# A change to a kernel

A Trainium2 kernel in raw Bass. Each change is traced through the code before it is run; then its result is given, and at the end why.

## The inputs

From the reference program:

~~~python
D_MODEL = 1024
BATCH = 1
SEQ = 512
DEPTH = 2
DEC_BATCH = 8
DEC_SEQ = 16
PAST_LEN = 256
CHUNK = 64
WINDOW = 128
WINDOW_CHUNKS = WINDOW // CHUNK
H_A = 8
KV_A = 2
G_A = H_A // KV_A
HD_A = 64
H_B = 8
Q_LORA = 384
KV_LORA = 256
NOPE_B = 64
ROPE_B = 32
HALF_B = ROPE_B // 2
V_B = 64
ROPE_THETA = 10000.0
N_BUCKETS = 32
MAX_DISTANCE = 128
D_FF = int(math.ceil(8 * D_MODEL / 3 / 256)) * 256
EPS = 1e-6
QBLOCK = 128
NEG = -1e30
SPLITS = [H_A * HD_A, KV_A * HD_A, KV_A * HD_A, Q_LORA, KV_LORA, ROPE_B, D_MODEL, D_MODEL]
D_IN = sum(SPLITS)
SPLIT_IDX = [int(i) for i in np.cumsum(SPLITS)[:-1]]
kernel_name = 'hybrid_swa_sink_mla_streaming_step'
_drawn_inputs = setup_inputs
def setup_inputs(seed: int = 0) -> dict:
    key = jax.random.key(seed)
    ks = jax.random.split(key, 24)
    def nrm(i, shape, scale):
        return jax.random.normal(ks[i], shape, jnp.float32) * scale
    wrows = min(WINDOW, PAST_LEN)
    return {
        'x_prompt': nrm(0, (BATCH, SEQ, D_MODEL), 1.0),
        'x_sample': nrm(1, (DEC_BATCH, DEC_SEQ, D_MODEL), 1.0),
        'cache_a_k': nrm(2, (DEPTH, DEC_BATCH, wrows, KV_A, HD_A), 1.0),
        'cache_a_v': nrm(3, (DEPTH, DEC_BATCH, wrows, KV_A, HD_A), 1.0),
        'cache_b_ckv': nrm(4, (DEPTH, DEC_BATCH, PAST_LEN, KV_LORA), 1.0),
        'cache_b_kpe': nrm(5, (DEPTH, DEC_BATCH, PAST_LEN, ROPE_B), 1.0),
        'rel_table': nrm(6, (N_BUCKETS, H_A), 0.5),
        'g_mix': 1.0 + nrm(7, (DEPTH, D_MODEL), 0.01),
        'w_in': nrm(8, (DEPTH, D_MODEL, D_IN), D_MODEL ** -0.5),
        'sink_a': nrm(9, (DEPTH, H_A), 0.5),
        'g_cq': 1.0 + nrm(10, (DEPTH, Q_LORA), 0.01),
        'w_uq': nrm(11, (DEPTH, Q_LORA, H_B * (NOPE_B + ROPE_B)), Q_LORA ** -0.5),
        'g_ckv': 1.0 + nrm(12, (DEPTH, KV_LORA), 0.01),
        'w_ukv': nrm(13, (DEPTH, KV_LORA, H_B * (NOPE_B + V_B)), KV_LORA ** -0.5),
        'w_oa': nrm(14, (DEPTH, H_A * HD_A, D_MODEL), (H_A * HD_A) ** -0.5),
        'w_ob': nrm(15, (DEPTH, H_B * V_B, D_MODEL), (H_B * V_B) ** -0.5),
        'w_out': nrm(16, (DEPTH, D_MODEL, D_MODEL), D_MODEL ** -0.5),
        'g_ffn': 1.0 + nrm(17, (DEPTH, D_MODEL), 0.01),
        'w_gate': nrm(18, (DEPTH, D_MODEL, D_FF), D_MODEL ** -0.5),
        'w_up': nrm(19, (DEPTH, D_MODEL, D_FF), D_MODEL ** -0.5),
        'w_down': nrm(20, (DEPTH, D_FF, D_MODEL), D_FF ** -0.5),
        'g_final': 1.0 + nrm(21, (D_MODEL,), 0.01),
    }
def setup_inputs(seed=0):
    import zlib
    import numpy as np
    out = dict(_drawn_inputs(seed))
    spreads = {}
    factors = {'g_mix': 5.52,
     'sink_a': 64.0,
     'g_cq': 8.0,
     'g_ckv': 5.74,
     'g_ffn': 5.419,
     'g_final': 30.078}
    for name, (base, spread) in spreads.items():
        noise = np.random.default_rng([zlib.crc32(name.encode()), seed]).standard_normal(out[name].shape)
        drawn = base * np.exp(spread * noise) if base else spread * noise
        out[name] = __import__('jax').numpy.asarray(drawn.astype(out[name].dtype))
    for name, factor in factors.items():
        out[name] = (out[name] * factor).astype(out[name].dtype)
    return out
~~~

## The kernel

This version passes the check below. Parts that the changes do not touch are left out, as marked.

~~~python
import math
from contextlib import ExitStack
import numpy as np
import concourse.bass as bass
from concourse import mybir
F32 = mybir.dt.float32
F32R = mybir.dt.float32r
ALU = mybir.AluOpType
ACT = mybir.ActivationFunctionType
AX = mybir.AxisListType
P = 128
D_MODEL, DEPTH = 1024, 2
SEQ, DEC_BATCH, DEC_SEQ, PAST = 512, 8, 16, 256
CHUNK, WINDOW = 64, 128
KV_A, G_A, HD_A = 2, 4, 64
H_B, NOPE, ROPE, V_B = 8, 64, 32, 64
Q_LORA, KV_LORA = 384, 256
D_FF = 2816
# ... lines 19 to 21 left out
T = SEQ + DEC_BATCH * DEC_SEQ
HALF = T // 2
KD = D_MODEL // P
KQ, KC = Q_LORA // P, KV_LORA // P
# ... lines 26 to 28 left out
SCALE_A, SCALE_B = HD_A**-0.5, QK_B**-0.5
SEEN = PAST - (PAST // CHUNK - 1) * CHUNK
KEYS_A = SEEN + DEC_SEQ
KEYS_B = PAST + DEC_SEQ
REL = 192
FF_PASSES = [8, 8, D_FF // P - 16]
N_IN = 12
GATES = 2 * KD
GATES_A = 1 + N_CHUNK // 2 + DEC_BATCH // 4
# ... lines 38 to 40 left out
UNIT_GB = UNIT_UKV + 2
UNIT_MERGE = UNIT_GB + GATES - GATES_A + 1
UNIT_OUT = UNIT_MERGE + KD
UNIT_FF = UNIT_OUT + KD
UNITS = UNIT_FF + sum(2 * n + KD for n in FF_PASSES)
# ... lines 46 to 49 left out
TILE_UV = TILE_UK + H_B // 2
TILE_MERGE = TILE_UV + N_QT
TILE_OUT = TILE_MERGE + 2 * KD
# ... lines 53 to 59 stand in the diff
O_SA, O_B = N_CHUNK, N_CHUNK + DEC_BATCH
O_SB = O_B + N_QT
O_GROUPS = O_SB + DEC_BATCH
# ... lines 63 to 75 left out
def gate_started(j):
    part = gate_part(j)
    return part[0] if part and part[1] == 0 else None
def gate_ended(j):
    part = gate_part(j)
# ... lines 81 to 87 left out
class Signal:
    def __init__(self, sem, per_layer, first=0):
        self.sem, self.per_layer, self.first, self.n, self.base = sem, per_layer, first, 0, None
    def layer(self, l):
        self.base, self.n = l * self.per_layer + self.first, 0
    def fire(self, ins):
# ... lines 94 to 99 stand in the diff
    def leave(self, times):
        assert self.n == self.at + self.each, (self.n - self.at, self.each)
        self.base, self.n = self.kept, self.at + self.each * times
    def done(self):
        assert self.n == self.per_layer, (self.n, self.per_layer)
def build(nc, io):
    with ExitStack() as ctx:
        base = (nc.sbuf_base + 31) // 32 * 32
        arena = [base]
        def at(name, shape, dt, offset):
            return nc.alloc_sbuf_tensor_at(name, shape, dt, offset=offset)
        def keep(name, shape, dt=F32):
            size = 4 * int(np.prod(shape[1:]))
            t = at(name, shape, dt, arena[0])
            arena[0] += (size + 31) // 32 * 32
            return t
        def sem(name):
            return ctx.enter_context(nc.semaphore(name))
        xT = keep("xT", [P, KD, T])
        h_hi, h_lo = keep("h_hi", [P, KD, T], F32R), keep("h_lo", [P, KD, T], F32R)
        w_raw = keep("w_raw", [P, 2, KD * P])
        w_hi, w_lo = keep("w_hi", [P, 2, KD * P], F32R), keep("w_lo", [P, 2, KD * P], F32R)
        ident, ones = keep("ident", [P, P]), keep("ones", [P, P])
        rope_cos, rope_sin, rope_sign = keep("rope_cos", [P, T]), keep("rope_sin", [P, T]), keep("rope_sign", [P, 1])
        rstd = keep("rstd", [P, T])
        rstd_off = arena[0]
        rstd_q, rstd_c = keep("rstd_q", [P, T]), keep("rstd_c", [P, T])
        sum_off = arena[0]
        sum_x, sum_c = keep("sum_x", [P, T]), keep("sum_c", [P, T])
        sq_off = arena[0]
        sq = keep("sq", [P, 2, T])
        bias_p, bias_s = keep("bias_p", [P, 4, WINDOW]), keep("bias_s", [P, KEYS_A])
        g_norm = keep("g_norm", [P, 2 * DEPTH + 1, KD])
        g_cq, g_ckv = keep("g_cq", [P, DEPTH, KQ]), keep("g_ckv", [P, DEPTH, KC])
        sink_p, sink_s = keep("sink_p", [P, DEPTH, 4]), keep("sink_s", [P, DEPTH, 1])
# ... lines 135 to 140 stand in the diff
        B0 = A0 + 8 * T * 4
        qB = at("qB", [P, H_B, T], F32, B0)
# ... lines 143 to 148 stand in the diff
        cvn = at("cvn", [DEC_SEQ, DEC_BATCH, KV_LORA], F32, B0)
        C0 = B0 + H_B * T * 4
        kB = at("kB", [QK_B, H_B, SEQ], F32, C0)
        cq_hi = at("cq_hi", [P, KQ, T], F32R, C0)
        cq_lo = at("cq_lo", [P, KQ, T], F32R, C0 + KQ * T * 4)
        cq_raw = at("cq_raw", [P, KQ, T], F32, A0 + 4 * T * 4)
# ... lines 155 to 179 left out
        end = I0 + 4 * KC * KEYS_B * 4
        assert end <= nc.sbuf_usable_end, (end, nc.sbuf_usable_end)
        mix_hi, mix_lo = at("mix_hi", [P, KD, T], F32R, A0), at("mix_lo", [P, KD, T], F32R, A0 + KD * T * 4)
# ... lines 183 to 188 stand in the diff
        rel_row = at("rel_row", [8, REL], F32, A0 + 64 + 4 * REL)
        acc = ctx.enter_context(nc.psum_tensor("acc", [P, 2, 2, 512], F32))
        psS = ctx.enter_context(nc.psum_tensor("psS", [P, 2, 512], F32))
        psU = ctx.enter_context(nc.psum_tensor("psU", [P, 2, 512], F32))
        psT, psO = psU[:, 0, :], psU[:, 1, :]
        bank = [psS[:, 0, :], psS[:, 1, :], psT, psO]
        const_loaded = sem("const_loaded")
        x_loaded = [sem(f"x_loaded{k}") for k in range(KD)]
        g_loaded = sem("g_norm_loaded")
        table_loaded = sem("table_loaded")
        consts_made = sem("consts_made")
        rel_done, rel_copied, rel_stored = sem("rel_done"), sem("rel_copied"), sem("rel_stored")
        bias_loaded = sem("bias_loaded")
        w_loaded = [sem("w_loaded0"), sem("w_loaded1")]
        s_w_hi, s_w_lo, w_started = sem("w_hi_made"), sem("w_lo_made"), sem("unit_started")
        acc_full, s_evac = sem("acc_full"), sem("evacuated")
        s_h, s_xsum, s_csum = sem("h_ready"), sem("xsum_ready"), sem("csum_ready")
        s_sq, s_warm = sem("squared"), sem("table_loaded_early")
        stat_done, s_sqrt = sem("stat_done"), sem("sqrt_done")
# ... lines 208 to 222 left out
        s_ohi, s_osplit = sem("o_hi_ready"), sem("o_split_ready")
        s_sig, s_mix, s_silu, s_act = sem("gate_tanh_done"), sem("mix_ready"), sem("silu_done"), sem("act_ready")
        gate_full, s_gate_evac = sem("gate_full"), sem("gate_evacuated")
# ... lines 226 to 231 stand in the diff
        def window_bank(s, g):
            return psS[:, g, :] if s == 0 else acc[:, 1, g, :]
        def score_bank(j):
            return psS[:, j % 2, :] if j % 4 < 2 else acc[:, 1, j % 2, :]
        def acc2(m):
            return acc[:, m % 2, :, 0:HALF]
        def two(ap):
            return ap.rearrange("p (a b) -> p a b", a=2)
        def free3(ap):
            return ap.rearrange("p (a b) -> p a b", b=P)
        def wait_alone(engine, sem_, value):
            engine.wait_ge(sem_, value)
            engine.sem_inc(waits_counted, 1)
        block = ctx.enter_context(nc.Block())
# ... lines 246 to 258 stand in the diff
                sp.dma_start(w_raw[:, slot, :], io["w"][n]).then_inc(w_loaded[slot], 16)
            def loads(l, first, count):
                with sp.Fori(0, count // 2) as i:
                    for s in range(2):
                        load(l * UNITS + i * 2 + (first + s), s)
            for n in range(2, AHEAD_RAW):
                load(n, n % 2)
            for name, t in (("g_cq", g_cq), ("g_ckv", g_ckv), ("sink_p", sink_p), ("sink_s", sink_s)):
                sp.dma_start(t[:, :, :], io[name]).then_inc(const_loaded, 16)
            sp.dma_start(ident[:, :], io["ident"]).then_inc(const_loaded, 16)
            for name, t in (("rope_cos", rope_cos), ("rope_sin", rope_sin), ("rope_sign", rope_sign)):
                sp.dma_start(t[:, :], io[name]).then_inc(const_loaded, 16)
            sp.wait_ge(rel_copied, 1)
            sp.dma_start(io["rel_rows"].rearrange("h (q r) -> h q r", r=REL),
                         rel_row[:, :].unsqueeze(1).to_broadcast([8, CHUNK, REL])).then_inc(rel_stored, 16)
            sp.wait_ge(rel_stored, 16)
            for h in range(8):
                bands = io["rel_rows"][h, CHUNK - 1:CHUNK - 1 + CHUNK * (REL - 1)].rearrange("(q r) -> q r", r=REL - 1)
                hh = h % 2
                sp.dma_start(bias_p[hh * CHUNK:(hh + 1) * CHUNK, h // 2, :], bands[:, 0:WINDOW]).then_inc(bias_loaded, 16)
# ... lines 279 to 285 stand in the diff
                sp.dma_start(va_c[0:SEEN, :, :], io["va_c"][l]).then_inc(acache_loaded, 16)
                loads(l, AHEAD_RAW + 4, N_IN - 6)
                def store_gate(g):
                    sp.wait_ge(s_sig, l * GATES + (g + 1))
                    sp.dma_start(io["gates"][l * GATES + g], gate[:, g % 2, :]).then_inc(gates_stored[g % 2], 16)
                for n in range(N_IN + 2, UNIT_UQ + 3):
# ... lines 292 to 294 left out
                    if n == N_IN + 6:
                        wait_alone(sp, s_kpe, l + 1)
                        sp.wait_ge(s_evac, l * TILES + (CREDIT + N_IN))
# ... lines 298 to 341 left out
                def gates_back(c):
# ... lines 343 to 346 left out
                    for q in range(2):
                        sp.wait_ge(gates_stored[q], l * (8 * GATES) + 16 * (c + 1))
                        sp.dma_start(tmp[2 * (c % 2) + q][:, :], io["gates"][l * GATES + (2 * c + q)]).then_inc(gates_in[c % 2], 16)
# ... lines 350 to 352 left out
                store_gate(GATES - 1)
                for c in range(2, KD):
# ... lines 355 to 385 stand in the diff
            sqr, sqt = Signal(s_sq, 5 + 2 * KD, KD), Signal(s_sqrt, 4)
            def high(l, k, i=None, each=0):
                slot, pair = k % 2, k // 2
                loaded = l * (16 * UNITS // 2) + 16 * (pair + 1)
                used = l * UNITS + k
                if i is not None:
                    loaded, used = loaded + i * (8 * each), used + i * each
                act.wait_ge(w_loaded[slot], loaded)
# ... lines 394 to 411 stand in the diff
            def exps(l, j, parts, width, src, with_sink):
                act.wait_ge(s_maxed, l * JOBS + (j + 1))
# ... lines 414 to 469 left out
            def jobs(l, first, last, exp, turn, out, lead):
                exp(l, first)
                for j in range(first, last):
# ... lines 473 to 483 left out
                    if gate_started(j) is not None:
                        high(l, gate_unit(gate_started(j)) + 1)
# ... lines 486 to 515 stand in the diff
                        act.activation(vwin[:, 4 * r:4 * r + 4, :], free3(bank[r]), ACT.Copy).then_inc(s_vprep_c, 1)
                    else:
                        act.activation(va_c[SEEN:KEYS_A, 4 * (r - 2):4 * (r - 1), :], free3(bank[r])[0:DEC_SEQ],
                                       ACT.Copy).then_inc(s_vprep_c, 1)
# ... lines 520 to 522 left out
                for t, (u, block_) in enumerate(UQ_AT):
                    if block_ == 0:
                        high(l, UNIT_UQ + u + 1)
                    if t >= 2:
                        act.wait_ge(acc_full, l * TILES + (TILE_UQ + t + 1))
                        act.activation(two(qB[0:NOPE, 2 * (t - 2) + 1, :]), acc2(t)[NOPE:P], ACT.Copy,
                                       scale=SCALE_B).then_inc(s_nope, 1)
# ... lines 530 to 568 left out
                unit, tile = UNIT_FF, TILE_FF
                for p, n in enumerate(FF_PASSES):
                    if p == 0:
# ... lines 572 to 574 left out
                        act.wait_ge(s_evac, l * TILES + (CREDIT + tile + 1))
                        act.activation(tmp[0][:, :], tmp[0][:, :], ACT.Silu).then_inc(s_silu, 1)
                        unit, tile, n = unit + 2, tile + 2, n - 1
                    with act.Fori(0, n) as i:
                        high(l, unit + 2, i, 2)
                        act.wait_ge(s_evac, l * TILES + i * 2 + (CREDIT + tile + 1))
                        act.activation(tmp[0][:, :], tmp[0][:, :], ACT.Silu).then_inc(s_silu, 1)
                        high(l, unit + 3, i, 2)
                    unit, tile = unit + 2 * n, tile + 2 * n
                    if p < len(FF_PASSES) - 1:
# ... lines 585 to 590 stand in the diff
                                high(l, unit + c + 2)
                            act.wait_ge(s_evac, l * TILES + (CREDIT + tile + c + 1))
                            if c >= 3:
                                act.wait_ge(s_h, l * 2 * KD + (2 * KD + c - 1))
                            sqr.fire(act.activation(sum_x[:, :] if c == 0 else sq[:, c % 2, :], xT[:, c, :], ACT.Square))
# ... lines 596 to 610 stand in the diff
                pe.wait_ge(s_w_lo, n + 1)
            def tile_free(m):
                pe.wait_ge(s_evac, m + 1)
            def reduce_sum(src, dst):
                for half in range(2):
                    last = pe.matmul(dst[:, half, 0:HALF], ones[:, :], src[:, half * HALF:(half + 1) * HALF],
                                     start=True, stop=True)
                last.then_inc(stat_done, 1)
            pe.wait_ge(table_loaded, 32)
            pe.matmul(psU[0:8, 0, 0:REL], table[:, :], onehot[:, :], start=True, stop=True).then_inc(rel_done, 1)
# ... lines 621 to 769 left out
            def pair(l, i, unit, tile_, hi, lo, n_k, last_wait=None):
                for s in range(2):
                    u, m = l * UNITS + (unit + s), l * TILES + (tile_ + s)
                    if i is not None:
                        u, m = u + i * 2, m + i * 2
                    unit_ready(u)
                    tile_free(m)
                    passes(tile_ + s, s, [(k, hi[:, k, :], lo[:, k, :]) for k in range(n_k)], True, last_wait)
            def first_pair(l, unit, tile_, h_seen, sums):
                for s in range(2):
                    unit_ready(l * UNITS + (unit + s))
                    tile_free(l * TILES + (tile_ + s))
                    for k in range(KD):
                        if s == 0 and k == KD - 2:
                            pe.wait_ge(s_xsum, sums)
                            reduce_sum(sum_x, psS)
                        if s == 0:
                            pe.wait_ge(s_h, h_seen + (k + 1))
                        for w, x, s0, s1 in ((w_hi, h_hi, k == 0, False), (w_hi, h_lo, False, False), (w_lo, h_hi, False, k == KD - 1)):
                            for half in range(2):
                                last = pe.matmul(acc[:, s, half, 0:HALF], w[:, s, k * P:(k + 1) * P],
                                                 x[:, k, half * HALF:(half + 1) * HALF], start=s0, stop=s1)
# ... lines 792 to 802 stand in the diff
                            last = pe.matmul(acc[:, m % 2, half, 0:HALF], w, x[:, half * HALF:(half + 1) * HALF],
                                             start=s0, stop=s1)
                            if starts:
# ... lines 806 to 824 stand in the diff
                for r in range(4):
                    for i in range(4):
                        if r < 2:
                            c = 4 * r + i
                            t0 = max(c - 1, 0) * CHUNK
                            last = pe.transpose(bank[r][:, i * P:(i + 1) * P], vT[:, t0:t0 + P], ident[:, :])
                        else:
                            t0 = SEQ + (4 * (r - 2) + i) * DEC_SEQ
                            last = pe.transpose(bank[r][0:DEC_SEQ, i * P:(i + 1) * P], vT[:, t0:t0 + DEC_SEQ], ident[:, :])
                    last.then_inc(s_vprep, 1)
                pe.wait_ge(s_evac, T0 + (CREDIT + N_IN - 1))
# ... lines 836 to 933 left out
                unit, tile_, seen = UNIT_FF, TILE_FF, 0
                for p, n in enumerate(FF_PASSES):
                    n_k, rest = n, n
                    if p == 0:
                        first_pair(l, unit, tile_, l * 2 * KD + KD, l * 2 + 2)
                        unit, tile_, rest = unit + 2, tile_ + 2, n - 1
                    with pe.Fori(0, rest) as i:
# ... lines 941 to 953 stand in the diff
            def signal(name, s, per, first=0):
                sig[name] = Signal(s, per, first)
                return sig[name]
            chain = signal("chain", dve_chain, N_CHAIN)
            evac = signal("evac", s_evac, TILES, CREDIT)
            hr = signal("h", s_h, 2 * KD, KD)
# ... lines 960 to 965 stand in the diff
            qr = signal("q", s_q, 2)
            newc = signal("newcols", s_newcols, DEC_BATCH)
# ... lines 968 to 974 left out
            def then(s, ins, alone=False):
                v = s.fire(ins)
                if alone:
                    wait_alone(dve, s.sem, v)
                else:
                    dve.wait_ge(s.sem, v)
            def fill(l, m):
                dve.wait_ge(acc_full, l * TILES + (m + 1))
# ... lines 983 to 985 left out
            dve.memset(ones[:, :], 1.0).then_inc(consts_made, 1)
            dve.wait_ge(consts_made, 2)
            for n in range(CREDIT):
                dve.memset(nm[:, 0, n:n + 1], 0.0).then_inc(s_evac, 1)
# ... lines 990 to 1009 stand in the diff
            dve.wait_ge(const_loaded, 16 * 8)
            def invert(l, k, t, alone=False):
                dve.wait_ge(s_sqrt, l * 4 + (k + 1))
                then(chain, dve.reciprocal(t[:, :], t[:, :]), alone)
            def add_square(l, k, i, total, s):
                dve.wait_ge(s_sq, l * (5 + 2 * KD) + (KD + k + 1))
                then(s, dve.tensor_tensor(total[:, :], total[:, :], sq[:, i % 2, :], ALU.add))
            def after(v):
                dve.wait_ge(dve_chain, v)
# ... lines 1019 to 1090 left out
            def jobs(l, first, last, step, lead):
                step(l, first, None)
                for j in range(first, last):
                    step(l, j + 1 if j + 1 < last else None, j)
                    if j == first:
                        gate_out(l, lead)
                    elif gate_ended(j - 1) is not None:
# ... lines 1098 to 1108 stand in the diff
                        add_square(l, j, j, sum_c, csum if j == KQ - 1 else chain)
                for j in range(KC):
# ... lines 1111 to 1215 left out
                for p, n in enumerate(FF_PASSES):
                    with dve.Fori(0, n) as i:
# ... lines 1218 to 1222 left out
                        dve.wait_ge(acc_full, l * TILES + i * 2 + (tile_ + 2))
                        then(evac, dve.tensor_tensor(two(tmp[1][:, :]), acc2(1), two(rstd[:, :]), ALU.mult))
                        dve.wait_ge(s_silu, l * (D_FF // P) + i + (silus + 1))
# ... lines 1226 to 1230 left out
                        for name in each:
                            sig[name].leave(n)
                    tile_, silus = tile_ + 2 * n, silus + n
# ... lines 1234 to 1256 stand in the diff
    exact = nb // 2
    n = np.abs(rel)
    nf = np.maximum(n, 1).astype(np.float32)
# ... lines 1260 to 1263 left out
def _rope_tables():
    pos = np.concatenate([np.arange(SEQ), np.tile(PAST + np.arange(DEC_SEQ), DEC_BATCH)]).astype(np.float32)
    half = ROPE // 2
    inv = np.float32(10000.0) ** (-np.arange(half, dtype=np.float32) / half)
    ang = (inv.astype(np.float32)[:, None] * pos[None, :]).astype(np.float32)
    cos, sin = np.tile(np.cos(ang), (H_B, 1)), np.tile(np.sin(ang), (H_B, 1))
    sign = np.ones((P, 1), np.float32)
# ... lines 1271 to 1277 stand in the diff
        n = l * UNITS
        wi = w_in[l].reshape(KD, P, -1)
# ... lines 1280 to 1295 left out
        half = ROPE // 2
        tiles = [wq[..., NOPE:NOPE + half], wq[..., NOPE + half:]] + [wq[:, :, h:h + 2, :NOPE] for h in range(0, H_B, 2)]
        for (u, first), w in zip(UQ_AT, tiles):
# ... lines 1299 to 1301 left out
        units[n] = wkv[..., :NOPE].transpose(1, 2, 0, 3, 4).reshape(P, KD, P)
# ... lines 1303 to 1320 left out
        for count in FF_PASSES:
# ... lines 1322 to 1333 left out
def kernel(x_prompt, x_sample, cache_a_k, cache_a_v, cache_b_ckv, cache_b_kpe, rel_table, g_mix, w_in, sink_a,
# ... lines 1335 to 1374 left out
    io = {k: nc.dram_tensor(f"in_{k}", v.shape, F32, kind="ExternalInput").ap() for k, v in arrays.items()}
    io |= {k: nc.dram_tensor(f"out_{k}", v, F32, kind="ExternalOutput").ap() for k, v in outs.items()}
    io["rel_rows"] = nc.dram_tensor("rel_rows", (8, CHUNK * REL), F32, kind="Internal").ap()
    io["turned"] = nc.dram_tensor("turned", (DEPTH, 2, P, T), F32, kind="Internal").ap()
    io["gates"] = nc.dram_tensor("gates", (DEPTH * GATES, P, T), F32, kind="Internal").ap()
# ... lines 1380 to 1392 left out
        res.append((p_, np.concatenate([o_, s_], axis=2).reshape(DEPTH, DEC_BATCH, WINDOW, KV_A, HD_A)))
# ... lines 1394 to 1396 left out
    return tuple(np.ascontiguousarray(v) for v in (
        y_p, y_s, res[0][0], res[1][0], parts[0][0], parts[1][0], res[0][1], res[1][1], parts[0][1], parts[1][1]))
~~~

## The check

Each version is built for the chip and then run in the instruction-level simulator with its race detector on. The run must end, and the outputs must be finite and agree with the reference within bounds. A version can fail by a data race, a semaphore race, a deadlock, NaN or inf, wrong values, a read of memory that it has not written, or a refusal by the build. The simulator fills memory that was never written with NaN and refuses most reads of bytes that still belong to an earlier tile. The race detector takes semaphore waits and drains, with what follows from them, as order. Queue order serves between TensorE's matmuls and transposes, except in the row-tile case below; on another engine it does not order a compute instruction's write after an earlier compute instruction's read, whatever the distance. It also counts as data races, when nothing orders them, two engines on one PSUM bank and 32-partition quadrant, reads included; two matmuls from different row tiles of one tiling mode into one bank and quadrant; and two Pool instructions in which different Q7 cores both read or both write the same 16 partitions, the cores being counted from each operand's start partition. A wait on an engine's compute instruction covers its earlier compute instructions. Most reads of SBUF or PSUM bytes last written under another tensor's name are refused, padding included.

## Change 1, to the kernel above

~~~diff
--- before.py
+++ after.py
@@ -53,7 +53,10 @@
 TILE_FF = TILE_OUT + KD
 TILES = TILE_FF + sum(2 * n + KD for n in FF_PASSES)
 AHEAD_RAW, AHEAD_HI = 4, 2
-POOL_Y = (2, 5, 7)
+LEAD = 3
+CUT = 2 * P
+POOL_Y = (2, 5)
+DVE_Y = ((0, 2), (3, 5), (6, 7), (7, 8))
 CREDIT = 2
 J_A, J_SA, J_B, J_SB = 0, N_CHUNK, N_CHUNK + DEC_BATCH, N_CHUNK + DEC_BATCH + N_QT * H_B
 JOBS = J_SB + DEC_BATCH
@@ -94,6 +97,8 @@
         ins.then_inc(self.sem, 1)
         self.n += 1
         return (self.base if self.base is not None else 0) + self.n
+    def skip(self, n):
+        self.n += n
     def enter(self, i, each):
         self.kept, self.each, self.at = self.base, each, self.n
         self.base = self.base + i * each
@@ -135,6 +140,7 @@
         eps, warm = keep("eps", [P, 1]), keep("warm", [P, 1])
         nm, sd = keep("nm", [P, 2, 4]), keep("sd", [P, 2, 4])
         den, se, rd = keep("den", [P, 2, 4]), keep("se", [P, 2, 4]), keep("rd", [P, 2, 4])
+        rstd5 = keep("rstd5", [P, T // P])
         A0 = arena[0]
         o_all = at("o_all", [P, 8, T], F32, A0)
         oaT, obT = o_all[:, 0:4, :], o_all[:, 4:8, :]
@@ -143,6 +149,7 @@
         qA = at("qA", [P, 4 * T], F32, B0)
         qA_p = qA[:, 0:4 * SEQ].rearrange("p (c j q) -> p c j q", j=4, q=CHUNK)
         qA_s = qA[:, 4 * SEQ:4 * T].rearrange("p (b j q) -> p b j q", j=4, q=DEC_SEQ)
+        sq_all = at("sq_all", [P, KD, T], F32, B0)
         kT = at("kT", [P, T], F32, B0 + 16 * T)
         vT = at("vT", [P, T], F32, B0 + 20 * T)
         vwin = at("vwin", [P, N_CHUNK, P], F32, B0 + 24 * T)
@@ -183,6 +190,7 @@
         o_hi = at("o_hi", [P, 8, T], F32R, A0 + 2 * KD * T * 4)
         o_lo = at("o_lo", [P, 8, T], F32R, A0 + 3 * KD * T * 4)
         assert A0 + 4 * KD * T * 4 <= H0
+        diag = at("diag", [P, T], F32, A0 + 2 * KD * T * 4)
         act_hi, act_lo = at("act_hi", [P, KD, T], F32R, A0), at("act_lo", [P, KD, T], F32R, A0 + KD * T * 4)
         table = at("table", [N_BUCKETS, 8], F32, A0)
         onehot = at("onehot", [N_BUCKETS, REL], F32, A0 + 64)
@@ -226,6 +234,10 @@
         gates_stored = [sem("gates_stored0"), sem("gates_stored1")]
         gates_in = [sem("gates_back0"), sem("gates_back1")]
         s_y, s_y_pool, s_xg = sem("y_ready"), sem("y_ready_pool"), sem("x_times_g")
+        s_hhi, s_cq_scaled = sem("h_hi_ready"), sem("cq_scaled")
+        s_part, s_last, s_final_add, s_final_sq = sem("part_full"), sem("last_x"), sem("final_added"), sem("final_squared")
+        s_tokens, s_tok_root, s_tok_inv = sem("token_sums"), sem("token_roots"), sem("token_rstd")
+        s_diag, s_spread_rstd, spread_copied = sem("diag_ready"), sem("rstd_spread"), sem("rstd_copied")
         dve_chain = sem("dve_chain")
         waits_counted = sem("waits_counted")
         cache_out, new_out, y_out = sem("cache_rows_out"), sem("new_rows_out"), sem("y_out")
@@ -246,13 +258,12 @@
         @block.sync
         def _(sp):
             sp.dma_start(w_raw[:, 0, :], io["w"][0]).then_inc(w_loaded[0], 16)
+            sp.dma_start(g_norm[:, :, :], io["g_norm"]).then_inc(g_loaded, 16)
+            sp.dma_start(w_raw[:, 1, :], io["w"][1]).then_inc(w_loaded[1], 16)
+            for k in range(KD // 2, KD):
+                sp.dma_start(xT[:, k, :], io["xT"][:, k, :]).then_inc(x_loaded[k], 16)
             sp.dma_start(table[:, :], io["rel_table"]).then_inc(table_loaded, 16)
             sp.dma_start(onehot[:, :], io["onehot"]).then_inc(table_loaded, 16)
-            sp.dma_start(g_norm[:, :, :], io["g_norm"]).then_inc(g_loaded, 16)
-            for k in range(KD):
-                sp.dma_start(xT[:, k, :], io["xT"][:, k, :]).then_inc(x_loaded[k], 16)
-                if k == 3:
-                    sp.dma_start(w_raw[:, 1, :], io["w"][1]).then_inc(w_loaded[1], 16)
             def load(n, slot):
                 sp.wait_ge(s_w_hi, n - 1)
                 sp.wait_ge(s_w_lo, n - 1)
@@ -279,7 +290,7 @@
                 sp.dma_start(bias_s[h * DEC_SEQ:(h + 1) * DEC_SEQ, :], bands[0:DEC_SEQ, 0:KEYS_A]).then_inc(bias_loaded, 16)
             sp.dma_start(io["old_k"], io["cache_k"][:, DEC_SEQ:, :]).then_inc(cache_out, 16)
             sp.dma_start(io["old_v"], io["cache_v"][:, DEC_SEQ:, :]).then_inc(cache_out, 16)
-            with sp.Fori(0, DEPTH) as l:
+            for l in range(DEPTH):
                 loads(l, AHEAD_RAW, 4)
                 sp.wait_ge(s_evac, l * TILES + (CREDIT + 1))
                 sp.dma_start(ka_c[:, :, :], io["ka_c"][l]).then_inc(acache_loaded, 16)
@@ -355,31 +366,24 @@
                     load(l * UNITS + (UNIT_MERGE + 1 + c), (1 + c) % 2)
                     gates_back(c)
                 load(l * UNITS + (UNIT_MERGE + 1 + KD), 1)
-                loads(l, UNIT_MERGE + 2 + KD, UNITS + AHEAD_RAW - UNIT_MERGE - 2 - KD)
-            for k in range(KD):
-                if k in POOL_Y:
-                    sp.wait_ge(s_y_pool, POOL_Y.index(k) + 1)
-                else:
-                    sp.wait_ge(s_y, k + 1 - sum(j < k for j in POOL_Y))
-                sp.dma_start(io["yT"][:, k, :], xT[:, k, :]).then_inc(y_out, 16)
-            sp.wait_ge(y_out, 16 * KD)
+                loads(l, UNIT_MERGE + 2 + KD, UNITS + (AHEAD_RAW if l < DEPTH - 1 else 0) - UNIT_MERGE - 2 - KD)
+            for n, (a, b) in enumerate(DVE_Y):
+                sp.wait_ge(s_y, n + 1)
+                sp.dma_start(io["yT"][:, a:b, :], xT[:, a:b, :]).then_inc(y_out, 16)
+            sp.wait_ge(y_out, 16 * (len(DVE_Y) + len(POOL_Y)))
             sp.wait_ge(new_out, 4 * 16 * DEPTH)
             sp.wait_ge(cache_out, 32)
         @block.gpsimd
         def _(pool):
             pool.memset(eps[:, :], EPS).then_inc(consts_made, 1)
-            for s in range(2):
-                pool.wait_ge(s_w_hi, s + 1)
-                pool.tensor_tensor(w_lo[:, s, :], w_raw[:, s, :], w_hi[:, s, :], ALU.subtract).then_inc(s_w_lo, 1)
-            with pool.Fori(0, (DEPTH * UNITS + AHEAD_HI) // 2 - 1) as i:
+            with pool.Fori(0, DEPTH * UNITS // 2 - 1) as i:
                 for s in range(2):
                     pool.wait_ge(s_w_hi, i * 2 + (s + 3))
                     pool.wait_ge(w_started, i * 2 + (s + 2))
                     pool.tensor_tensor(w_lo[:, s, :], w_raw[:, s, :], w_hi[:, s, :], ALU.subtract).then_inc(s_w_lo, 1)
-            pool.wait_ge(s_sqrt, DEPTH * 4 + 1)
-            pool.wait_ge(dve_chain, PROLOGUE_CHAIN + DEPTH * N_CHAIN + 1)
+            pool.wait_ge(s_xg, KD)
+            pool.wait_ge(spread_copied, 1)
             for n, k in enumerate(POOL_Y):
-                pool.wait_ge(s_xg, n + 1)
                 pool.tensor_tensor(xT[:, k, :], xT[:, k, :], rstd[:, :], ALU.mult).then_inc(s_y_pool, 1)
         @block.scalar
         def _(act):
@@ -394,18 +398,29 @@
                 act.wait_ge(w_started, used)
                 act.activation(w_hi[:, slot, :], w_raw[:, slot, :], ACT.Copy).then_inc(s_w_hi, 1)
             def root(l, k, src, dst, n):
+                if l * 4 + k > 0:
+                    act.wait_ge(s_warm, l * 4 + k)
                 act.activation(warm[:, :], eps[:, :], ACT.Sqrt).then_inc(s_warm, 1)
                 act.wait_ge(stat_done, l * 4 + (k + 1))
                 sqt.fire(act.activation(two(dst[:, :]), src[:, :, 0:HALF], ACT.Sqrt, bias=eps[:, 0:1], scale=1.0 / n))
+            for k in range(KD // 2):
+                act.dma_start(xT[:, k, :], io["xT"][:, k, :]).then_inc(x_loaded[k], 16)
+            def first_hi(n):
+                act.wait_ge(w_loaded[n], 16)
+                act.activation(w_hi[:, n, :], w_raw[:, n, :], ACT.Copy).then_inc(s_w_hi, 1)
+            def first_square(k):
+                act.activation(sq_all[:, k, :], xT[:, k, :], ACT.Square).then_inc(s_sq, 1)
+            first_hi(0)
+            act.wait_ge(g_loaded, 16)
             for k in range(KD):
-                if k in (0, 4):
-                    n = k // 4
-                    act.wait_ge(w_loaded[n], 16)
-                    act.activation(w_hi[:, n, :], w_raw[:, n, :], ACT.Copy).then_inc(s_w_hi, 1)
+                if k == LEAD:
+                    first_hi(1)
                 act.wait_ge(x_loaded[k], 16)
-                if k >= 3:
-                    act.wait_ge(s_h, k - 1)
-                act.activation(sum_x[:, :] if k == 0 else sq[:, k % 2, :], xT[:, k, :], ACT.Square).then_inc(s_sq, 1)
+                act.activation(h_hi[:, k, :], xT[:, k, :], ACT.Copy, scale=g_norm[:, 0, k:k + 1]).then_inc(s_hhi, 1)
+                if k >= 4:
+                    first_square(k - 4)
+            for k in range(KD - 4, KD):
+                first_square(k)
             act.wait_ge(rel_done, 1)
             act.activation(rel_row[:, :], psU[0:8, 0, 0:REL], ACT.Copy).then_inc(rel_copied, 1)
             act.wait_ge(consts_made, 2)
@@ -486,30 +501,38 @@
                 out(l, last - 1)
                 if gate_ended(last - 1) is not None:
                     sigmoid(l, gate_ended(last - 1))
-            with act.Fori(0, DEPTH) as l:
+            for l in range(DEPTH):
                 sqr.layer(l)
                 sqt.layer(l)
                 for m in range(N_IN):
                     if m == 0:
+                        act.wait_ge(acc_full, l * TILES + 1)
+                        high(l, AHEAD_HI)
+                        for j in range(2):
+                            act.wait_ge(acc_full, l * TILES + (j + 1))
+                            act.activation(two(cq_raw[:, j, :]), acc2(j), ACT.Copy).then_inc(s_evac, 1)
                         root(l, 0, psS, rstd, D_MODEL)
                     elif m == 1:
                         high(l, m + AHEAD_HI)
-                        act.wait_ge(s_evac, l * TILES + (CREDIT + 1))
+                        act.wait_ge(s_cq_scaled, l * 2 + 1)
                         sqr.fire(act.activation(sum_c[:, :], cq_raw[:, 0, :], ACT.Square))
                     elif m in (2, 3):
-                        act.wait_ge(s_evac, l * TILES + (CREDIT + m))
+                        if m == 2:
+                            act.wait_ge(s_cq_scaled, l * 2 + 2)
+                        else:
+                            act.wait_ge(s_evac, l * TILES + (CREDIT + m))
                         sqr.fire(act.activation(sq[:, (m - 1) % 2, :], cq_raw[:, m - 1, :], ACT.Square))
                     elif m == 4:
                         act.wait_ge(stat_done, l * 4 + 2)
                     if m in (4, 5):
                         act.wait_ge(s_evac, l * TILES + (CREDIT + m))
                         sqr.fire(act.activation(sum_c[:, :] if m == 4 else sq[:, 1, :], ckvT[:, m - 4, :], ACT.Square))
-                    if m != 1 and m < N_IN - 1:
+                    if m == 6:
+                        root(l, 2, psU, rstd_c, KV_LORA)
+                    if 1 < m < N_IN - 1:
                         high(l, m + AHEAD_HI)
-                    if m == 5:
+                    if m == 4:
                         root(l, 1, psS, rstd_q, Q_LORA)
-                    elif m == 6:
-                        root(l, 2, psU, rstd_c, KV_LORA)
                 for r in range(4):
                     act.wait_ge(s_vprep, l * 4 + (r + 1))
                     if r < 2:
@@ -585,6 +608,24 @@
                         with act.Fori(0, KD // 2) as i:
                             high(l, unit + 2, i, 2)
                             high(l, unit + 3, i, 2)
+                    elif l == DEPTH - 1:
+                        act.wait_ge(s_warm, DEPTH * 4)
+                        act.activation(warm[:, :], eps[:, :], ACT.Sqrt).then_inc(s_warm, 1)
+                        for c in range(KD):
+                            if c < KD - 2:
+                                high(l, unit + c + 2)
+                            for n, (t0, t1) in enumerate([(0, T)] if c < KD - 1 else [(0, CUT), (CUT, T)]):
+                                if c < KD - 1:
+                                    act.wait_ge(s_evac, l * TILES + (CREDIT + tile + c + 1))
+                                else:
+                                    act.wait_ge(s_last, n + 1)
+                                if c >= 3 and n == 0:
+                                    act.wait_ge(s_final_add, c - 2)
+                                act.activation(sum_x[:, t0:t1] if c == 0 else sq[:, c % 2, t0:t1], xT[:, c, t0:t1],
+                                               ACT.Square).then_inc(s_final_sq, 1)
+                            if c < KD - 1:
+                                act.activation(xT[:, c, :], xT[:, c, :], ACT.Copy,
+                                               scale=g_norm[:, 2 * DEPTH, c:c + 1]).then_inc(s_xg, 1)
                     else:
                         for c in range(KD):
                             if c < KD - 1:
@@ -596,15 +637,17 @@
                         high(l, unit + KD + 1)
                     unit, tile = unit + KD, tile + KD
                 assert unit == UNITS and tile == TILES
-                sqr.done()
-                sqt.done()
-            act.activation(warm[:, :], eps[:, :], ACT.Sqrt).then_inc(s_warm, 1)
-            act.wait_ge(stat_done, DEPTH * 4 + 1)
-            act.activation(two(rstd[:, :]), psS[:, :, 0:HALF], ACT.Sqrt, bias=eps[:, 0:1],
-                           scale=1.0 / D_MODEL).then_inc(s_sqrt, 1)
-            act.wait_ge(s_h, DEPTH * 2 * KD + KD)
-            for k in POOL_Y:
-                act.activation(xT[:, k, :], xT[:, k, :], ACT.Copy, scale=g_norm[:, 2 * DEPTH, k:k + 1]).then_inc(s_xg, 1)
+                if l < DEPTH - 1:
+                    sqr.done()
+                    sqt.done()
+            act.wait_ge(s_tokens, 1)
+            act.activation(rstd5[:, :], psU[:, 1, 0:T // P], ACT.Sqrt, bias=eps[:, 0:1], scale=1.0 / D_MODEL).then_inc(s_tok_root, 1)
+            act.activation(xT[:, KD - 1, :], xT[:, KD - 1, :], ACT.Copy, scale=g_norm[:, 2 * DEPTH, KD - 1:KD]).then_inc(s_xg, 1)
+            act.wait_ge(s_spread_rstd, 1)
+            act.activation(two(rstd[:, :]), psS[:, :, 0:HALF], ACT.Copy).then_inc(spread_copied, 1)
+            for n, k in enumerate(POOL_Y):
+                act.wait_ge(s_y_pool, n + 1)
+                act.dma_start(io["yT"][:, k, :], xT[:, k, :]).then_inc(y_out, 16)
         @block.tensor
         def _(pe):
             def unit_ready(n):
@@ -792,11 +835,49 @@
                                 if s0 and half == 0:
                                     last.then_inc(w_started, 1)
                     last.then_inc(acc_full, 1)
-            def passes(m, slot, blocks, starts, last_wait=None):
+            def lead_block(l, s, k, h_seen):
+                if k == 0:
+                    unit_ready(l * UNITS + s)
+                    tile_free(l * TILES + s)
+                if s == 0:
+                    pe.wait_ge(s_h, h_seen + (k + 1))
+                for w, x, s0, s1 in ((w_hi, h_hi, k == 0, False), (w_hi, h_lo, False, False), (w_lo, h_hi, False, k == KD - 1)):
+                    for half in range(2):
+                        last = pe.matmul(acc[:, s, half, 0:HALF], w[:, s, k * P:(k + 1) * P],
+                                         x[:, k, half * HALF:(half + 1) * HALF], start=s0, stop=s1)
+                        if s0 and half == 0:
+                            last.then_inc(w_started, 1)
+                if k == KD - 1:
+                    last.then_inc(acc_full, 1)
+            def lead_pair(l, h_seen):
+                for k in range(KD + LEAD):
+                    if k < KD:
+                        lead_block(l, 0, k, h_seen)
+                    if k >= LEAD:
+                        lead_block(l, 1, k - LEAD, h_seen)
+            def sum_of_x(l):
+                pe.wait_ge(s_xsum, l * 2 + 1)
+                reduce_sum(sum_x, psS)
+            def sum_of_cq(l):
+                pe.wait_ge(s_csum, l * 2 + 1)
+                pe.wait_ge(s_sqrt, l * 4 + 1)
+                reduce_sum(sum_c, psS)
+            def sum_of_ckv(l):
+                pe.wait_ge(s_csum, l * 2 + 2)
+                pe.wait_ge(rel_copied, 1)
+                reduce_sum(sum_c, psU)
+            def in_tile(l, m, between=None):
+                unit_ready(l * UNITS + m)
+                tile_free(l * TILES + m)
+                passes(m, m % 2, [(k, h_hi[:, k, :], h_lo[:, k, :]) for k in range(KD)], True, None,
+                       None if between is None else lambda: between(l))
+            def passes(m, slot, blocks, starts, last_wait=None, between=None):
                 for a, (bi, xh, xl) in enumerate(blocks):
                     final = a == len(blocks) - 1
                     if last_wait is not None and final:
                         pe.wait_ge(*last_wait)
+                    if between is not None and a == len(blocks) // 2:
+                        between()
                     whi, wlo = w_hi[:, slot, bi * P:(bi + 1) * P], w_lo[:, slot, bi * P:(bi + 1) * P]
                     for w, x, s0, s1 in ((whi, xh, a == 0, False), (whi, xl, False, False), (wlo, xh, False, final)):
                         for half in range(2):
@@ -806,19 +887,32 @@
                                 last.then_inc(w_started, 1)
                                 starts = False
                 last.then_inc(acc_full, 1)
-            with pe.Fori(0, DEPTH) as l:
+            def last_tiles(l, unit, tile_, n_k):
+                u, m = l * UNITS + unit, l * TILES + tile_
+                unit_ready(u)
+                tile_free(m)
+                passes(tile_, unit % 2, [(k, act_hi[:, k, :], act_lo[:, k, :]) for k in range(n_k)], True)
+                unit_ready(u + 1)
+                tile_free(m + 1)
+                s = (unit + 1) % 2
+                for part, (t0, t1) in enumerate([(0, CUT), (CUT, T)]):
+                    for k in range(n_k):
+                        whi, wlo = w_hi[:, s, k * P:(k + 1) * P], w_lo[:, s, k * P:(k + 1) * P]
+                        for w, x, s0, s1 in ((whi, act_hi, k == 0, False), (whi, act_lo, False, False),
+                                             (wlo, act_hi, False, k == n_k - 1)):
+                            last = pe.matmul(acc[:, (tile_ + 1) % 2, part, 0:t1 - t0], w, x[:, k, t0:t1], start=s0, stop=s1)
+                    last.then_inc(s_part, 1)
+            for l in range(DEPTH):
                 T0 = l * TILES
-                first_pair(l, 0, 0, l * 2 * KD, l * 2 + 1)
-                pair(l, None, 2, 2, h_hi, h_lo, KD)
-                pe.wait_ge(s_csum, l * 2 + 1)
-                pe.wait_ge(s_sqrt, l * 4 + 1)
-                reduce_sum(sum_c, psS)
-                pair(l, None, 4, 4, h_hi, h_lo, KD)
-                pe.wait_ge(s_csum, l * 2 + 2)
-                pe.wait_ge(rel_copied, 1)
-                reduce_sum(sum_c, psU)
-                with pe.Fori(0, 3) as i:
-                    pair(l, i, 6, 6, h_hi, h_lo, KD)
+                lead_pair(l, l * 2 * KD)
+                in_tile(l, 2, sum_of_x)
+                in_tile(l, 3)
+                in_tile(l, 4, sum_of_cq)
+                in_tile(l, 5)
+                in_tile(l, 6, sum_of_ckv)
+                in_tile(l, 7)
+                with pe.Fori(0, 2) as i:
+                    pair(l, i, 8, 8, h_hi, h_lo, KD)
                 pe.wait_ge(s_evac, T0 + (CREDIT + KQ + KC + 3))
                 pe.wait_ge(s_sqrt, l * 4 + 3)
                 pe.wait_ge(const_loaded, 16 * 8)
@@ -941,13 +1035,31 @@
                         pair(l, i, unit, tile_, h_hi, h_lo, KD)
                     unit, tile_, seen = unit + 2 * rest, tile_ + 2 * rest, seen + n
                     wait_alone(pe, s_act, l * (D_FF // P) + (seen - 1))
-                    with pe.Fori(0, KD // 2) as i:
-                        pair(l, i, unit, tile_, act_hi, act_lo, n_k, (s_act, l * (D_FF // P) + seen))
+                    seen_all = (s_act, l * (D_FF // P) + seen)
+                    if l < DEPTH - 1 or p < len(FF_PASSES) - 1:
+                        with pe.Fori(0, KD // 2) as i:
+                            pair(l, i, unit, tile_, act_hi, act_lo, n_k, seen_all)
+                    else:
+                        with pe.Fori(0, KD // 2 - 1) as i:
+                            pair(l, i, unit, tile_, act_hi, act_lo, n_k, seen_all)
+                        last_tiles(l, unit + KD - 2, tile_ + KD - 2, n_k)
                     unit, tile_ = unit + KD, tile_ + KD
                 assert unit == UNITS and tile_ == TILES
-            pe.wait_ge(s_xsum, DEPTH * 2 + 1)
-            reduce_sum(sum_x, psS)
-            pe.matmul(psU[:, 0, 0:P], ones[:, :], ident[:, :], start=True, stop=True).then_inc(w_started, 1)
+            def token_sums(src, first, last_, start, stop):
+                for j in range(first, last_):
+                    out = pe.matmul(psU[:, 1, j:j + 1], src[:, j * P:(j + 1) * P], ones[:, 0:1], start=start and j == first,
+                                    stop=stop, skip_group_check=True)
+                return out
+            pe.wait_ge(s_final_add, KD - 2)
+            token_sums(sum_x, 0, T // P, True, False)
+            pe.wait_ge(s_final_sq, KD)
+            token_sums(sq[:, (KD - 1) % 2, :], 0, CUT // P, False, True)
+            pe.wait_ge(s_final_sq, KD + 1)
+            token_sums(sq[:, (KD - 1) % 2, :], CUT // P, T // P, False, True).then_inc(s_tokens, 1)
+            pe.wait_ge(s_diag, 1)
+            for half in range(2):
+                last = pe.matmul(psS[:, half, 0:HALF], ones[:, :], diag[:, half * HALF:(half + 1) * HALF], start=True, stop=True)
+            last.then_inc(s_spread_rstd, 1)
         @block.vector
         def _(dve):
             sig = {}
@@ -960,6 +1072,7 @@
             xsum = signal("xsum", s_xsum, 2, 1)
             csum = signal("csum", s_csum, 2)
             cqr = signal("cq", s_cq, KQ)
+            cqs = signal("cqs", s_cq_scaled, 2)
             ckr = signal("ckv", s_ckv, KC)
             csp = signal("csplit", s_csplit, KC)
             kpr = signal("kpe", s_kpe, 1)
@@ -990,20 +1103,28 @@
                 dve.wait_ge(s_evac, n + 1)
             dve.wait_ge(g_loaded, 16)
             count = 0
+            def first_lo(n):
+                dve.wait_ge(s_w_hi, n + 1)
+                dve.tensor_tensor(w_lo[:, n, :], w_raw[:, n, :], w_hi[:, n, :], ALU.subtract).then_inc(s_w_lo, 1)
+            def first_add(k):
+                dve.wait_ge(s_sq, k + 1)
+                if k > 1:
+                    dve.wait_ge(dve_chain, k - 1)
+                a = dve.tensor_tensor(sum_x[:, :], sq_all[:, 0, :] if k == 1 else sum_x[:, :], sq_all[:, k, :], ALU.add)
+                a.then_inc(s_xsum if k == KD - 1 else dve_chain, 1)
+            first_lo(0)
             for k in range(KD):
-                dve.wait_ge(x_loaded[k], 16)
-                dve.tensor_scalar(h_hi[:, k, :], xT[:, k, :], g_norm[:, 0, k:k + 1], None, ALU.mult).then_inc(dve_chain, 1)
-                count += 1
-                dve.wait_ge(dve_chain, count)
-                if k > 0:
-                    dve.wait_ge(s_sq, k + 1)
-                    a = dve.tensor_tensor(sum_x[:, :], sum_x[:, :], sq[:, k % 2, :], ALU.add)
-                    a.then_inc(s_xsum if k == KD - 1 else dve_chain, 1)
-                    if k < KD - 1:
-                        count += 1
-                        dve.wait_ge(dve_chain, count)
+                if k == LEAD:
+                    first_lo(1)
+                dve.wait_ge(s_hhi, k + 1)
                 dve.scalar_tensor_tensor(h_lo[:, k, :], xT[:, k, :], g_norm[:, 0, k:k + 1], h_hi[:, k, :],
                                          ALU.mult, ALU.subtract).then_inc(s_h, 1)
+                if k >= 6:
+                    first_add(k - 5)
+                    count += 1
+            for k in range(3, KD):
+                first_add(k)
+                count += k < KD - 1
             dve.wait_ge(s_h, KD)
             assert count == PROLOGUE_CHAIN
             chain.first = count
@@ -1098,11 +1219,31 @@
                         gate_out(l, gate_ended(j - 1))
                 if gate_ended(last - 1) is not None:
                     gate_out(l, gate_ended(last - 1))
-            with dve.Fori(0, DEPTH) as l:
+            def final(l, tile_):
+                for c in range(KD):
+                    if c < KD - 1:
+                        fill(l, tile_ + c)
+                        then(evac, dve.tensor_tensor(two(xT[:, c, :]), acc2(tile_ + c), two(xT[:, c, :]), ALU.add))
+                        if c > 0:
+                            dve.wait_ge(s_final_sq, c + 1)
+                            dve.tensor_tensor(sum_x[:, :], sum_x[:, :], sq[:, c % 2, :], ALU.add).then_inc(s_final_add, 1)
+                            dve.wait_ge(s_final_add, c)
+                    else:
+                        for part, (t0, t1) in enumerate([(0, CUT), (CUT, T)]):
+                            dve.wait_ge(s_part, part + 1)
+                            dve.tensor_tensor(xT[:, c, t0:t1], acc[:, (tile_ + c) % 2, part, 0:t1 - t0], xT[:, c, t0:t1],
+                                              ALU.add).then_inc(s_last, 1)
+            for l in range(DEPTH):
                 for s in sig.values():
                     s.layer(l)
                 invert(l, 0, rstd)
-                for j in range(KQ):
+                evac.skip(2)
+                for j in range(2):
+                    dve.wait_ge(s_evac, l * TILES + (CREDIT + j + 1))
+                    then(cqs, dve.tensor_tensor(cq_raw[:, j, :], cq_raw[:, j, :], rstd[:, :], ALU.mult))
+                    if j > 0:
+                        add_square(l, j, j, sum_c, chain)
+                for j in range(2, KQ):
                     fill(l, j)
                     then(evac, dve.tensor_tensor(two(cq_raw[:, j, :]), acc2(j), two(rstd[:, :]), ALU.mult))
                     if j > 0:
@@ -1234,23 +1375,28 @@
                     if p < len(FF_PASSES) - 1:
                         for c in range(KD):
                             residual(c, tile_ + c, None, None)
+                    elif l == DEPTH - 1:
+                        final(l, tile_)
                     else:
                         for c in range(KD):
                             residual(c, tile_ + c, 5 + KD + c, g_norm[:, l * 2 + 2, c:c + 1])
                     tile_ += KD
                 assert tile_ == TILES
                 for name, s in sig.items():
-                    assert s.n == s.per_layer, (name, s.n, s.per_layer)
-            dve.wait_ge(s_sqrt, DEPTH * 4 + 1)
-            end_ = chain.first + DEPTH * N_CHAIN
-            dve.reciprocal(rstd[:, :], rstd[:, :]).then_inc(dve_chain, 1)
-            dve.wait_ge(dve_chain, end_ + 1)
-            for k in range(KD):
-                if k not in POOL_Y:
-                    dve.scalar_tensor_tensor(xT[:, k, :], xT[:, k, :], g_norm[:, 2 * DEPTH, k:k + 1], rstd[:, :],
-                                             ALU.mult, ALU.mult).then_inc(s_y, 1)
+                    assert l == DEPTH - 1 or s.n == s.per_layer, (name, s.n, s.per_layer)
+            dve.wait_ge(s_tok_root, 1)
+            dve.reciprocal(rstd5[:, :], rstd5[:, :]).then_inc(s_tok_inv, 1)
+            dve.wait_ge(s_tok_inv, 1)
+            dve.tensor_tensor(free3(diag[:, :]), ident[:, :].unsqueeze(1).to_broadcast([P, T // P, P]),
+                              rstd5[:, :].unsqueeze(2).to_broadcast([P, T // P, P]), ALU.mult).then_inc(s_diag, 1)
+            dve.wait_ge(s_spread_rstd, 1)
+            dve.wait_ge(s_xg, KD)
+            for a, b in DVE_Y:
+                for k in range(a, b):
+                    last = dve.tensor_tensor(two(xT[:, k, :]), two(xT[:, k, :]), psS[:, :, 0:HALF], ALU.mult)
+                last.then_inc(s_y, 1)
 N_CHAIN = 281
-PROLOGUE_CHAIN = 2 * KD - 2
+PROLOGUE_CHAIN = KD - 2
 def _rel_onehot():
     rel = np.arange(REL) - (WINDOW - 1)
     nb = N_BUCKETS // 2
@@ -1271,7 +1417,7 @@
     sign[6 * half:7 * half] = -1
     return cos, sin * sign, (sign * SCALE_B).astype(np.float32)
 def _weight_units(w_in, w_uq, w_ukv, w_oa, w_ob, w_out, w_gate, w_up, w_down):
-    units = np.zeros((DEPTH * UNITS + AHEAD_RAW, P, KD, P), np.float32)
+    units = np.zeros((DEPTH * UNITS, P, KD, P), np.float32)
     cut = np.cumsum([0, 512, 128, 128, Q_LORA, KV_LORA, ROPE, D_MODEL, D_MODEL])
     swap = np.r_[ROPE // 2:ROPE, 0:ROPE // 2]
     for l in range(DEPTH):
~~~

### Trace

1. Hunks in order.
 - Constants: `LEAD = 3`, `CUT = 256`, `POOL_Y = (2, 5)`, `DVE_Y` covers k = 0,1,3,4,6,7.
 - `Signal.skip`; new SBUF `rstd5` (20 bytes, padded to 32), `sq_all` at B0, `diag` at A0 + 2·KD·T·4, aliasing `o_hi`.
 - New semaphores.
 - SP: load order, unrolled layer loop, last-layer load count, output stores.
 - Pool: prologue low halves move to DVE; the loop count shrinks; the final multiply waits on `s_xg` and `spread_copied`.
 - ACT: x loads, `h_hi` and squares in the prologue; raw evacuation of tiles 0 and 1; moved roots; final squares and x times g.
 - PE: `lead_pair`, `in_tile`, `last_tiles`, token sums and spread.
 - DVE: prologue, cq scaling, `final`, tail.
 - Host: `units` loses its AHEAD_RAW padding.

2. Weight counts. Units per layer: `UNITS` must be even for slot parity, as `loads` relies on. Pool runs DEPTH·UNITS/2 − 1 trips of two, starting at unit 2, so the low halves reach DEPTH·UNITS. ACT in the last layer makes `high(l, unit+c+2)` only for c < 6, ending at UNITS − 1. SP's last `loads` counts UNITS − UNIT_MERGE − 2 − KD, ending at UNITS − 1. The three agree with the array of DEPTH·UNITS. Does the removal of `w_started` from the last unit starve anyone? Pool's last trip waits for `i*2+(s+2)`; with i = D·U/2 − 2 and s = 1 that is D·U − 1, and unit D·U − 2 is started by `passes`. Closed.

3. Prologue `w_lo`. The DVE increments `s_w_lo` twice and Pool later. Could the two orders be ambiguous? Pool's first subtract waits `s_w_hi >= 3`, and `high(l, 2)` comes after `acc_full >= 1`, which needs unit 0's low half. Unit 1's low half is not implied by `acc_full >= 1` through tile 0 alone, so look at PE order: `lead_pair` issues block (1,0) at k = 3, before tile 0 ends at k = 7. That block calls `unit_ready(1)`, waiting `s_w_lo >= 2`. Hence `acc_full >= 1` follows both DVE increments. Closed, and Pool's first wait on `w_started >= 2` agrees: tile 0 starts first and tile 1 second.

4. `high(l, 2)` overwrites `w_hi` slot 0 after `w_started >= 2` as well as `acc_full`, which is after tile 0's last matmul. With the lead pair, `w_started` counts 2 while tile 0 is still reading slot 0 (blocks 3 to 7); the added `act.wait_ge(acc_full, l*TILES+1)` closes the `w_hi` overwrite. Pool's `w_lo` slot 0 overwrite waits `s_w_hi >= 3`, which follows that. SP's load of `w_raw` waits on `s_w_hi` and `s_w_lo` n − 1; `load(2)` waits for 1 and 1, DVE reading `w_raw` slot 0 first. For `w_lo >= 1` the increment is `first_lo(0)`. Closed. `high(l,3)` at m = 1 waits `w_started` 3, unit 2, after tile 1's matmuls on the queue; TensorE matmuls finish in order. Closed.

5. Prologue DVE. Does the order hang? `first_lo(1)` at k = 3 waits `s_w_hi >= 2`; ACT's `first_hi(1)` precedes h_hi 3. At k = 6 DVE runs `first_add(1)`, needing `s_sq >= 2`; ACT issues square 1 at k = 5. At k = 7 `first_add(2)` needs chain 1. Afterwards 3..7: chain waits 2 to 6, the last firing `s_xsum`. Chain fires for k = 1..6, six = KD − 2, equal to `PROLOGUE_CHAIN`; count = 2 + 4 = 6. Closed. The add at k = 7 waits for chain 6. Good.

6. `h_lo` reads `h_hi` after `s_hhi`, and `xT` after ACT's wait on `x_loaded`. DVE does not wait on `x_loaded` directly; the ACT wait comes before `s_hhi`, so order follows. `g_norm`: both wait on `g_loaded`. PE reads `h_hi` after `s_h`, following `s_hhi`. The `h_hi` write is F32R through ACT Copy with a pointer scale; ACT computes in fp32, so `h_lo` is x·g minus the rounded value. Legal as `w_hi` is made the same way.

7. `sq_all` at B0 spans KD·T·4 = 20480 bytes, B0 to B0 + 20480. It overlaps `qA`, `kT`, `vT` and `qB` names, written later. First writers there are evacuations of later input tiles by DVE (m ≥ 6). Is the `qA` write ordered after the `first_add` reads on DVE? Queue order does not serve, but `reduce_sum` waits `s_xsum >= 1`, the final add's increment, and tile 2 contains `sum_of_x`; later fills wait on `acc_full` for tiles after it. Closed. `table` and `onehot` at A0 are outside, and `rel_row` at A0 + 832 too. `cq_raw` sits at A0 + 10240, up to A0 + 17920, below B0 = A0 + 20480, so it does not meet `sq_all`.

8. `cq_raw` tiles 0 and 1 by ACT increment `s_evac`, as DVE does. At entry 2 CREDIT plus l·TILES evacuations have occurred; the next DVE evac is tile 2, after `s_cq_scaled` work that waits `CREDIT + 2`. In layer 1, ACT's wait on `acc_full l*TILES+1` follows tile 0, whose last block needs `s_h` up to l·2·KD+8, fired after all layer 0 evacuations. Closed. Previous contents at `cq_raw`: `act_hi`/`act_lo` occupy A0 to A0 + 40960, read by PE in layer 0's down projection, finished before these tiles. Layer 0's DVE writes there precede that as well.

9. ACT `root(0)` waits `stat_done >= l*4+1`, from `sum_of_x` halfway through tile 2. Tile 2 needs unit 2 hi (issued before), its low half, and `tile_free(2)`: `s_evac >= 3`, from ACT's first raw copy. No cycle. `tile_free(3)` needs the second copy. Tile 4 needs `s_evac` 5, tile 2's DVE evac, which needs rstd from `root(0)`; no cycle. `high(3)` comes after `root(0)`, only delaying. `sum_of_cq` in tile 4 needs `s_csum`, hence ACT squares at m = 1,2,3: m = 3 waits CREDIT + 3, tile 2's evac. Before that ACT runs high(4) at m = 2, needing unit 3 started; tile 3 needs unit 3 hi from m = 1. Tile 4 needs high(4). At m = 4 ACT waits `stat_done` 2, from mid tile 4, then square of `ckvT` 0 waiting CREDIT + 4, tile 3; then `high(6)`, `root(1)`. Tile 5 needs high(5), at m = 3 after its square; unit 4 started not required beyond `w_started` 5−... = l·UNITS+5−1 = 4: unit 3. Closed. At m = 6, `root(2)` waits `stat_done` 3 from mid tile 6; unit 6 was made at m = 4, and `s_csum` 2 needs the m = 5 square. `tile_free(6)` needs tile 4 evacuated, possible without `root(2)`. Unit 7 high is at m = 5. Closed.

10. `sum_c` reuse: ACT's m = 4 square waits `stat_done` 2, as before. `sq` slot 0 at m = 3 (sq[:,0]); m = 2 writes slot 1; m = 5 slot 1 again, after stat 2. `chain` count: cq adds j = 1 chain, j = 2 csum; unchanged.

11. Does `sum_of_x` write psS while ACT or DVE still uses it? At layer 1, psS held scores and sums from layer 0, already followed by evacuations of the whole feed-forward, and in layer 0's FFN `reduce_sum` itself. `sum_of_cq` waits `s_sqrt` 1. The psU sum waits `rel_copied`. Closed.

12. `root`: `warm` writes wait `s_warm >= l*4+k`. The last layer's final warm waits DEPTH·4 = 8 with all roots done. Closed.

13. `last_tiles`: no `w_started`, and `s_part` replaces `acc_full`. Tile parts use acc[:, 1, 0, 0:256] and acc[:, 1, 1, 0:384], both within 512 columns and separate banks, so DVE's part 0 read meets no PE write. `tile_free(m+1)` waits the evac of two tiles earlier. `act` readiness: the previous Fori of `pair` waited `s_act`. Closed. DVE `final` c < 7 fill through `acc_full`; `evac` fires before ACT's square wait.

14. Final squares: c = 0 to `sum_x`, count 1; c gives c + 1; c = 7 gives 8 and 9. DVE add c waits c + 1. `s_final_add` for c = 1..6 is six = KD − 2. ACT at c ≥ 3 waits c − 2: slot c%2 last read by add c − 2. Closed. `sum_x` at c = 0 overwrites the earlier statistic: PE's read ended before the FFN tiles. ACT's `xT` times g follows its own square in place: write after read on ACT. Queue order does not order a write after an earlier read on another engine than TensorE. Is there a wait between? For c: square reads xT[c] and increments `s_final_sq`; the next instruction writes xT[c] in place with no wait on that square. The passing code's only removed analogue waited `s_h` for the whole. Step 15 tests it.

15. In `final`, ACT waits between the square and the Copy: none; `act.wait_ge(s_evac, ...)` and `s_final_add` both precede the square. The square reads xT[:, c, :], the Copy writes the same bytes. `s_final_sq` c + 1 is awaited by DVE, not ACT. So the write after read on ACT has only queue order, which the check states does not count on another engine than TensorE, whatever the distance. For c = 7, `s_tokens` follows `s_final_sq >= KD+1`, so that one is ordered. For c = 0..6 nothing lies between. The same kind of pair in the prologue is read and read, harmless, so the pair here stands.

16. Remaining tail. Token columns in one bank use `start` once, per-column overwrite after; columns 2..4 of the first group accumulate correctly. `diag` in `o_hi` space is written whole before PE reads. Final DVE multiply reads psS while ACT copies psS to `rstd`: both wait `s_spread_rstd >= 1`. DVE additionally waits `s_xg >= KD`, whose eighth increment precedes ACT's psS Copy. DVE does not wait on `spread_copied`. ACT reads psS banks 0 and 1, all quadrants, while DVE's `tensor_tensor` reads psS[:, :, 0:HALF]. The check counts two engines on one bank and quadrant, reads included, and the Trainium skill's PSUM page says such a ScalarE read with a VectorE read raises a collision.

17. Weighing. Two unordered pairs stand: the ACT square against the in-place scale of `xT`, and ACT's psS copy against DVE's psS multiply. Both are printed and neither has a closing wait. No hang, build refusal or wrong count was found. The in-place pair is met first, in the last layer's final tiles; the bank conflict follows in the tail. The forecast is a data race.

Verdict before the run: it fails with a data race (chance of passing: 5 in 100).

### Result

The version failed with a data race.

~~~text
PsumBankConflict: PSUM bank conflict (core 0): DVE READ(psS) and the earlier Activation READ(psS) both use PSUM bank 4, partitions 0-31, and nothing orders them: the earlier instruction is Activation instruction #849 and engine DVE is only synchronized with Activation instructions through #848.
Prior Instruction I-2469 : ACT Activation wait:S[rstd_spread]>=1 out=[dt.float32@rstd_60_set:[[640, 128], [1, 640]]] in=[dt.float32@psS_set:[[1024, 128], [512, 2], [1, 320]], 0, 1, 0] func=ActivationFunctionType.Copy  update:S[rstd_copied]++1
Current Instruction I-11782 : DVE TensorTensor wait:S[x_times_g]>=8 out=[dt.float32@xT_49_set:[[5120, 128], [1, 640]]] in=[dt.float32@xT_49_set:[[5120, 128], [1, 640]], dt.float32@psS_set:[[1024, 128], [512, 2], [1, 320]]] op=AluOpType.mult 
~~~

## Trying a fix

Step 16 names it: Activation #849 copies `psS` to `rstd`, and DVE, synchronized through #848 by `s_xg`, reads bank 4. DVE must wait for `spread_copied`. Steps 14 and 15's unreported square-then-scale pair on `xT` has only queue order and also gets a wait.

~~~diff
--- before.py
+++ after.py
@@ -625,4 +625,5 @@
                                                ACT.Square).then_inc(s_final_sq, 1)
                             if c < KD - 1:
+                                act.wait_ge(s_final_sq, c + 1)
                                 act.activation(xT[:, c, :], xT[:, c, :], ACT.Copy,
                                                scale=g_norm[:, 2 * DEPTH, c:c + 1]).then_inc(s_xg, 1)
@@ -1390,5 +1391,5 @@
             dve.tensor_tensor(free3(diag[:, :]), ident[:, :].unsqueeze(1).to_broadcast([P, T // P, P]),
                               rstd5[:, :].unsqueeze(2).to_broadcast([P, T // P, P]), ALU.mult).then_inc(s_diag, 1)
-            dve.wait_ge(s_spread_rstd, 1)
+            dve.wait_ge(spread_copied, 1)
             dve.wait_ge(s_xg, KD)
             for a, b in DVE_Y:
~~~

`spread_copied` fires after ACT's read of `psS`, which itself waited for `s_spread_rstd`, so DVE's read follows both ACT and PE. The square of tile c brings `s_final_sq` to c + 1 for c below 7, so ACT's new wait is met by its own earlier instruction. No increment changes and no cycle forms. The remaining risk is a hidden fault in the output stores or in values; a pass is likely. Chance of passing: 87 in 100.

The patched version passed the check.

The pass confirms that DVE's wait on `spread_copied` cures the reported conflict; the patched version was not run on a chip. It gives up the overlap of ACT's copy with DVE's first output multiply. The `act.wait_ge(s_final_sq, c + 1)` line was not tested alone. The failing run reported nothing for that pair, so this wait may be more order than the check needs.

## Why change 1 failed

The deciding rule is the check's: two engines on one PSUM bank and quadrant need an order, reads included. Before the change ACT alone read the final sum in `psS` and wrote `rstd` in SBUF. DVE waited for that root through `s_sqrt` and multiplied from SBUF.

On a chip, reads that overlap would be harmed, and the shared wait makes overlap likely (not run): the Trainium skill's PSUM page measured ScalarE-read with VectorE-read raising a collision, with wrong data for the readers.

The trace in hindsight. Step 16 decided it, but step 17 ranked another pair ahead: its "The in-place pair is met first" is not borne out. The squares and in-place scales of `xT` for tiles 0 to 6 come before the reported copy in ACT's program, and the failing run reported none of them. The patched version adds a wait there, so its pass does not show whether the check needs it, and the chip stays unsettled.

Step 9 is false at "l·UNITS+5−1 = 4: unit 3": `used = l * UNITS + k` gives 5 for layer 0, so `high(5)` needs unit 4 started. Unit 4 needs tile 2's evacuation, which does not wait on `high(5)`, so there is still no cycle.

Step 4's "blocks 3 to 7" is off by one: `lead_pair` issues block 3 of tile 0 before block 0 of tile 1, so blocks 4 to 7 are left when `w_started` counts 2, and the added `acc_full` wait still covers them. Step 13's "no `w_started`, and `s_part` replaces `acc_full`" holds for the second of the last two tiles only; the first goes through `passes` with `starts` true, as step 2 says, and fires `acc_full`. Step 14's "PE's read ended before the FFN tiles" is false too: `first_pair` calls `reduce_sum(sum_x, psS)` inside the first feed-forward tile, at `k == KD - 2`, which is still long before the final squares.

Step 7 leaves out `vwin`, which lies at B0 + 15360 to B0 + 19456 inside `sq_all` and is written by ACT, not DVE. ACT writes it after `s_vprep`, which PE fires after its wait on `s_xsum`, so that write is ordered too. The other first writers at B0 rest on left-out lines. The pass settles the build, deadlock and value doubts.

To carry over. When a change makes two engines read one PSUM result after the same producer's semaphore, check that one read is ordered after the other or that they use different banks or different 32-partition quadrants; two reads of one bank and quadrant also conflict.
